# A change to a kernel

A Trainium2 kernel in Tile. Each change is traced through the code before it is run; then its result is given, and at the end why.

## The inputs

From the reference program:

~~~python
D_MODEL = 1024
BATCH = 1
SEQ = 512
DEPTH = 1
DEC_BATCH = 1
DEC_SEQ = 512
PAST_LEN = 128
N_MEM = 256
EPS = 1e-6
S5_WIDTH = D_MODEL // 2
S5_GROUP = 16
S5_GROUPS = S5_WIDTH // S5_GROUP
S5_STATE = 64
DIFF_HEADS = 4
DIFF_DH = D_MODEL // 16
DIFF_VDH = 2 * DIFF_DH
DIFF_QK_WIDTH = 2 * DIFF_HEADS * DIFF_DH
DIFF_WIDTH = DIFF_HEADS * DIFF_VDH
X_HEADS = 4
X_DH = D_MODEL // 8
X_WIDTH = X_HEADS * X_DH
BRANCH_WIDTH = D_MODEL // 2
N_BRANCH = 3
D_FF = -(-8 * D_MODEL // (3 * 256)) * 256
ROPE_THETA = 500000.0
ROPE_DIM = DIFF_DH // 4
Q_BLOCK = 128
IN_SPLITS = (S5_WIDTH,
             S5_WIDTH + DIFF_QK_WIDTH,
             S5_WIDTH + 2 * DIFF_QK_WIDTH,
             S5_WIDTH + 2 * DIFF_QK_WIDTH + DIFF_WIDTH,
             S5_WIDTH + 2 * DIFF_QK_WIDTH + DIFF_WIDTH + X_WIDTH)
IN_COLS = IN_SPLITS[-1] + N_BRANCH * D_MODEL
kernel_name = 'hybrid_s5_diffattn_memory_encoder'
~~~

The reference program's inputs, by name, type and shape:

~~~text
x_prompt: float32 [1, 512, 1024]
x_sample: float32 [1, 512, 1024]
mem_prompt: float32 [1, 256, 1024]
mem_sample: float32 [1, 256, 1024]
norm_mix: float32 [1, 1024]
norm_mem: float32 [1, 1024]
w_in: float32 [1, 1024, 5632]
s5_lambda_re: float32 [1, 2, 32, 64]
s5_lambda_im: float32 [1, 2, 32, 64]
s5_log_step: float32 [1, 2, 32]
s5_b_re: float32 [1, 2, 32, 64, 16]
s5_b_im: float32 [1, 2, 32, 64, 16]
s5_c_re: float32 [1, 2, 32, 16, 64]
s5_c_im: float32 [1, 2, 32, 16, 64]
s5_d: float32 [1, 512]
s5_w_glu: float32 [1, 512, 512]
s5_b_glu: float32 [1, 512]
diff_lambda_q1: float32 [1, 64]
diff_lambda_k1: float32 [1, 64]
diff_lambda_q2: float32 [1, 64]
diff_lambda_k2: float32 [1, 64]
diff_subln: float32 [1, 128]
w_mem_kv: float32 [1, 1024, 1024]
w_up: float32 [1, 3, 512, 1024]
w_out: float32 [1, 1024, 1024]
norm_ffn: float32 [1, 1024]
w_ffn_in: float32 [1, 1024, 5632]
w_ffn_out: float32 [1, 2816, 1024]
norm_final: float32 [1024]
~~~

## The kernel

This version passes the check below. Parts that the changes do not touch are left out, as marked.

~~~python
import math
from contextlib import ExitStack, contextmanager
import numpy as np
import concourse.bass as bass
import concourse.tile as tile
from concourse import mybir
from concourse._compat import with_exitstack
F32 = mybir.dt.float32
F32R = mybir.dt.float32r
I32 = mybir.dt.int32
AF = mybir.ActivationFunctionType
ALU = mybir.AluOpType
AX = mybir.AxisListType
PSUM = bass.MemoryType.PSUM
DRAM = bass.MemoryType.DRAM
P = 128
L = 512
DM = 1024
KD = DM // P
NS = 2
NT = NS * L
EPS = 1e-6
NMEM = 256
FF = 2816
KFF = FF // P
T = 8
NC = L // T
# ... lines 28 to 44 stand in the diff
    wp = ctx.enter_context(tc.tile_pool(name="wp", bufs=2))
    rp = ctx.enter_context(tc.tile_pool(name="rp", bufs=2))
    V.memset(rp.tile([P, 184], F32, name="pad_c", bufs=1), 0.0)
    pools = {}
    def open_tags(es, side=None, **tags):
        for tag, n in tags.items():
            pools[tag] = es.enter_context(tc.tile_pool(name=tag, bufs=n, side=side, reuse_waits="tile"))
    def open_banks(**tags):
        bank_es.close()
        for tag, n in tags.items():
            pools[tag] = bank_es.enter_context(tc.tile_pool(name=tag, bufs=n, space=PSUM, reuse_waits="tile"))
    bank_es = ExitStack()
    open_tags(ctx, ld=4)
    xp_es, phase = ExitStack(), ExitStack()
    open_tags(xp_es, side="right", xp=2 * KD)
    drp = ctx.enter_context(tc.tile_pool(name="drp", bufs=1, space=DRAM))
    def slot(tag, shape=(P, NT), dt=F32, name="sl"):
        return pools[tag].tile(list(shape), dt, tag=tag, name=name)
    def bank(tag="mm"):
        return pools[tag].tile([P, 512], F32, tag=tag, name="bk" + tag)
    def aux():
        return bank("tr")
    ident = cst.tile([P, P], F32, name="ident")
    nc.sync.dma_start(ident, a["ident"])
    vec = cst.tile([P, N_VEC], F32, name="vec")
# ... lines 70 to 72 left out
    V.memset(cst.tile([P, 8], F32, name="pad_l"), 0.0)
    epsc = cst.tile([P, 1], F32, name="epsc")
    S.activation(out=epsc, in_=onec[:, 0:1], func=AF.Copy, scale=EPS)
# ... lines 76 to 78 left out
    def split(hi, lo, src, scale=None):
        if scale is None:
            h = S.copy(hi, src)
            l_ = V.tensor_tensor(out=lo, in0=src, in1=hi.bitcast(F32), op=ALU.subtract)
        else:
            h = S.activation(out=hi, in_=src, func=AF.Copy, scale=scale)
            l_ = V.scalar_tensor_tensor(out=lo, in0=src, scalar=scale, in1=hi.bitcast(F32), op0=ALU.mult, op1=ALU.subtract)
        return h, l_
    last_w = last_s = None
    def weight(src, n=DM, tag=None):
        nonlocal last_w, last_s
        wf = wp.tile([P, DM], F32, tag="wf", name="wf")
        last_w = nc.sync.dma_start(wf[:, :n], src)
        wh, wl = (slot(tag, dt=F32R, name=n_) if tag else wp.tile([P, DM], F32R, tag=n_, name=n_) for n_ in ("wh", "wl"))
        last_s = split(wh[:, :n], wl[:, :n], wf[:, :n])
        return wh, wl
    last_mm = None
    def mm3(outs, wh, wl, xs, k, nk):
        nonlocal last_mm
        ws = slice(k * P, (k + 1) * P)
        for s, (xh, xl) in enumerate(xs):
            PE.matmul(outs[s], wh[:, ws], xh, start=(k == 0), stop=False)
            PE.matmul(outs[s], wh[:, ws], xl, start=False, stop=False)
        for s, (xh, xl) in enumerate(xs):
            last_mm = PE.matmul(outs[s], wl[:, ws], xh, start=False, stop=(k == nk - 1))
    def proj(src, hi, lo, nk=KD, seqs=(0, 1)):
        wh, wl = weight(src, nk * P)
        outs = []
        for s in seqs:
            cs = slice(s * L, (s + 1) * L)
            outs.append(bank())
            for k in range(nk):
                mm3(outs[-1:], wh, wl, [(hi[k][:, cs], lo[k][:, cs])], k, nk)
        return outs
    def sum_sq(acc, x_, first, n=L, eng=PO):
        if first:
            S.square(acc[:, :n], x_)
        else:
            sq = rp.tile([P, L], F32, tag="nsq", name="nsq", bufs=2)
            S.square(sq[:, :n], x_)
            eng.tensor_tensor(out=acc[:, :n], in0=acc[:, :n], in1=sq[:, :n], op=ALU.add)
    def new_acc():
        return rp.tile([P, L], F32, tag="acc", name="acc", bufs=2)
    def rstd(acc, n, nt=4):
        ss = aux()
# ... lines 124 to 132 stand in the diff
            PE.transpose(bc[:, t * P : (t + 1) * P], rs[:, t : t + 1].broadcast_to([P, P]), ident)
        return rs, bc
    open_banks(mm=4, tr=4)
    bD = drp.tile([3, 4, P, NT], F32, name="bD")
    gD = drp.tile([24, P, NT], F32, name="gD")
    mD = drp.tile([4, P, 2, L], F32, name="mD")
    yD = drp.tile([512, T, NS, NC], F32, name="yD")
    uD = drp.tile([512, T, NS, NC], F32, name="uD")
    kx = Ctx()
    kx.__dict__.update(tc=tc, nc=nc, a=a, slot=slot, open_tags=open_tags, aux=aux, drp=drp, ident=ident, vcol=vcol, uD=uD, yD=yD)
    s5 = s5_gen(kx)
    next(s5)
    xh = [slot("xp", dt=F32R, name=f"xh{k}") for k in range(KD)]
    xl = [slot("xp", dt=F32R, name=f"xl{k}") for k in range(KD)]
    mh = [slot("mem", [P, 2, L], F32R, f"mh{i}") for i in range(4)]
    ml = [slot("it" if i else "mem", [P, 2, L], F32R, f"ml{i}") for i in range(4)]
    def mem_part(i):
        mt_ = slot("ld", [P, 2, L], name="mt")
        nc.sync.dma_start(mt_, a["memT"][:, 2 * i : 2 * i + 2, :])
        for j in range(2):
            split(mh[i][:, j, :], ml[i][:, j, :], mt_[:, j, :], scale=vcol("norm_mem", 2 * i + j))
    def sums(src, tag="wb", ss=None, ts=range(4)):
        if ss is None:
            ss = rp.tile([P, 4], F32, tag="ss", name="ss", bufs=3)
        for t in ts:
            tk = slot(tag, [P, DM], name="tk")
            nc.sync.dma_start(tk, src[t])
            S.activation(out=tk, in_=tk, func=AF.Square, accum_out=ss[:, t : t + 1])
        return ss
    xt = [slot("su", [P, KD, L], name="xt0"), [slot("wb", [P, 2, L], name="xt1") for _ in range(4)]]
    xt = [[xt[0][:, k] for k in range(KD)], [xt[1][k // 2][:, k % 2] for k in range(KD)], xt[0], xt[1]]
    def x_load(s, ts=range(4)):
        for i in ts:
            nc.sync.dma_start(xt[2][:, 2 * i : 2 * i + 2] if s == 0 else xt[3][i], a["xT"][s, :, 2 * i : 2 * i + 2, :])
    def x_norm(s, bc, ks):
        cs = slice(s * L, (s + 1) * L)
        for k in ks:
            x_ = xt[s][k]
            V.scalar_tensor_tensor(out=x_, in0=x_, scalar=vcol("norm_mix", k), in1=bc, op0=ALU.mult, op1=ALU.mult)
            S.copy(xh[k][:, cs], x_)
            V.tensor_tensor(out=xl[k][:, cs], in0=x_, in1=xh[k].bitcast(F32)[:, cs], op=ALU.subtract)
    mhk = [mh[i // 2][:, i % 2, :] for i in range(KD)]
    mlk = [ml[i // 2][:, i % 2, :] for i in range(KD)]
    mf = None
    def mem_k(h, w):
        nonlocal mf
        o = aux()
        for i in range(KD):
            mm3([o], *w, [(mhk[i], mlk[i])], i, KD)
        if h % 2 == 0:
            mf = slot("ld", [P, 2, L], name="mf")
        S.copy(mf[:, h % 2], o)
        return mf
    ob = []
    def mem_v(c, w):
        wh, wl = w
        if c == 0:
            ob.extend(bank() for _ in range(4))
        for kk in range(2):
            kt = 2 * c + kk
            wsl = slice(kk * L, kk * L + L)
            for i in range(4):
                tk = slice(i * P, (i + 1) * P)
                PE.matmul(ob[i], mhk[kt][:, tk], wh[:, wsl], start=(kt == 0), stop=False)
                PE.matmul(ob[i], mhk[kt][:, tk], wl[:, wsl], start=False, stop=False)
                PE.matmul(ob[i], mlk[kt][:, tk], wh[:, wsl], start=False, stop=(kt == KD - 1))
    def queued():
        return tc.issue_after(last_w.ins)
    @contextmanager
    def yielding(sp):
        with tc.issue_after(sp[0].ins), tc.issue_after(sp[1].ins):
            yield
    mem_part(0)
    mw = [weight(a["w_mk"][0])]
    for i in range(1, 4):
        mem_part(i)
    mw.append(weight(a["w_mk"][1]))
    with queued():
        next(s5)
        ss0 = sums(a["xN"][0], ts=range(3))
    mem_k(0, mw[0])
    mw.append(weight(a["w_mk"][2]))
    with queued():
        sums(a["xN"][0], ss=ss0, ts=(3,))
        x_load(0, range(2))
    mf0 = mem_k(1, mw[1])
    mw.append(weight(a["w_mk"][3]))
    with queued():
        x_load(0, range(2, 4))
        ss1 = sums(a["xN"][1], ts=range(1))
    _, bc = factor(ss0, DM)
# ... lines 224 to 235 left out
    with yielding(last_s):
        x_norm(0, bc, range(6, 8))
        _, bc = factor(ss1, DM)
        x_norm(1, bc, range(2))
    mem_v(0, mw[4])
    mw.append(weight(a["w_mv"][2]))
    with yielding(last_s):
        x_norm(1, bc, range(2, 6))
    s5_from = last_s
    mem_v(1, mw[5])
    mw.append(weight(a["w_mv"][3]))
# ... lines 247 to 249 left out
    with yielding(last_s):
        x_norm(1, bc, range(6, 8))
    mem_v(2, mw[6])
    mem_v(3, mw[7])
    for s in range(NS):
        mf = slot("ld", [P, 2, L], name="mf")
        for j in range(2):
            S.copy(mf[:, j], ob[2 * s + j])
        nc.sync.dma_start(mD[2 + s], mf)
    uw = [weight(a["w_in"][t]) for t in range(2)]
    with tc.issue_after(s5_from[0].ins):
        next(s5)
    def x_of(k, s):
        return xh[k][:, s * L : (s + 1) * L], xl[k][:, s * L : (s + 1) * L]
    for t2 in range(2):
        if t2:
            uw = [weight(a["w_in"][2 + t]) for t in range(2)]
        us = [slot("ld", [P, T, NS, NC], name="ut") for _ in range(2)]
        for s in range(NS):
            for t in range(2):
                o = bank()
                for k in range(KD):
                    mm3([o], *uw[t], [x_of(k, s)], k, KD)
                S.copy(us[t][:, :, s, :], o.rearrange("p (j c) -> p j c", c=NC))
        for t in range(2):
            nc.sync.dma_start(uD[(2 * t2 + t) * P : (2 * t2 + t + 1) * P], us[t])
    todo = iter(range(24))
    def behind():
        return tc.issue_after(last_mm.ins)
    def gates(n):
        for _ in range(n):
            t = next(todo)
            o = proj(a["w_in"][20 + t], xh, xl)
            gt = slot("ld", name="gt")
            for s in range(NS):
                cs = slice(s * L, (s + 1) * L)
                S.activation(out=gt[:, cs], in_=o[s], func=AF.Tanh, scale=0.5)
            nc.sync.dma_start(gD[t], gt)
    next(s5)
    gates(NG[0])
    next(s5)
    gates(NG[1])
    with behind():
        next(s5)
    next(s5, None)
    open_tags(phase, zt=2, zy=4, zs=8)
# ... lines 296 to 298 left out
    for t in range(4):
        ut, yt = slot("zt", [P, T, NS, NC], name="zu"), slot("zy", [P, T, NS, NC], name="zy")
        nc.sync.dma_start(ut, uD[t * P : (t + 1) * P])
        nc.sync.dma_start(yt, yD[t * P : (t + 1) * P])
        V.scalar_tensor_tensor(out=yt, in0=ut, scalar=vcol("s5_d", t), in1=yt, op0=ALU.mult, op1=ALU.add)
        S.square(ut, yt)
        V.tensor_scalar(out=ut, in0=ut, scalar1=0.044715, scalar2=1.0, op0=ALU.mult, op1=ALU.add)
        V.tensor_tensor(out=ut, in0=ut, in1=yt, op=ALU.mult)
        S.activation(out=ut, in_=ut, func=AF.Tanh, scale=math.sqrt(2.0 / math.pi))
        V.scalar_tensor_tensor(out=yt, in0=ut, scalar=1.0, in1=yt, op0=ALU.add, op1=ALU.mult)
        for s in range(NS):
            split(*(z_[t][:, s * L : (s + 1) * L].rearrange("p (j c) -> p j c", j=T) for z_ in (zh, zl)), yt[:, :, s, :], scale=0.5)
        zs.append(yt)
    gates(NG[2])
    with behind():
        mrs = cst.tile([P, 4], F32, name="mrs")
        mbc = cst.tile([P, L], F32, name="mbc")
        rs_, bc = factor(sums(a["memN"], "ld"), DM)
        V.tensor_copy(mrs, rs_)
        S.copy(mbc, bc)
    bh = rp.tile([P, 4], F32, tag="bh", name="bh")
    V.tensor_scalar_mul(bh, vec[:, VEC["s5_b_glu"][0] : VEC["s5_b_glu"][0] + 4], 0.5)
    for t in range(4):
        o = proj(a["w_glu"][t], zh, zl, 4)
        sg = slot("zt", name="sg")
        for s in range(NS):
            S.activation(out=sg[:, s * L : (s + 1) * L], in_=o[s], func=AF.Tanh, scale=0.5, bias=bh[:, t : t + 1])
        for s in range(NS):
            g_ = sg[:, s * L : (s + 1) * L].rearrange("p (j c) -> p j c", j=T)
# ... lines 328 to 341 stand in the diff
    ves, mes = ExitStack(), ExitStack()
    open_tags(ves, v=4)
    open_tags(phase, mkv=8)
    lp = mes.enter_context(tc.tile_pool(name="lam", bufs=1, reuse_waits="tile"))
    lv = lp.tile([P, 4, 64], F32, tag="lv", name="lv", bufs=1)
    nc.sync.dma_start(lv, a["lamv"])
    V.tensor_tensor(out=lv[:, 0:2, :], in0=lv[:, 0:2, :], in1=lv[:, 2:4, :], op=ALU.mult)
    ld = lp.tile([P, 2], F32, tag="ld", name="ld", bufs=1)
    V.tensor_reduce(out=ld, in_=lv[:, 0:2, :], axis=AX.X, op=ALU.add)
    le = exp_small(nc, lp, ld, 2)
    nlam = cst.tile([P, 1], F32, name="nlam")
    V.tensor_scalar(out=nlam, in0=le[:, 1:2], scalar1=1.0, scalar2=-LAMBDA_INIT, op0=ALU.mult, op1=ALU.add)
    V.tensor_tensor(out=nlam, in0=nlam, in1=le[:, 0:1], op=ALU.subtract)
    g04 = cst.tile([P, 1], F32, name="g04")
    V.tensor_scalar_mul(g04, vcol("diff_subln"), 0.5 * (1.0 - LAMBDA_INIT))
    mkh, mkl, mvh, mvl = [], [], [], []
    for i in range(4):
        th, tl = slot("mkv", [P, 2, L], F32R, "mkvh"), slot("mkv", [P, 2, L], F32R, "mkvl")
        mt_ = slot("ld", [P, 2, L], name="mt")
        nc.sync.dma_start(mt_, mD[i])
        if i < 2:
            V.tensor_tensor(out=mt_, in0=mt_, in1=mbc.unsqueeze(1).broadcast_to([P, 2, L]), op=ALU.mult)
            split(th, tl, mt_)
        else:
            for j in range(2):
                split(th[:, j], tl[:, j], mt_[:, j], scale=mrs[:, 2 * i - 4 + j : 2 * i - 3 + j])
        if i < 2:
            mkh += [th[:, 0], th[:, 1]]
            mkl += [tl[:, 0], tl[:, 1]]
        else:
            mvh.append(th)
            mvl.append(tl)
    mes.close()
    open_banks(mm=2, sc=3, tr=2, oo=1)
    open_tags(phase, xT=4)
    xa = phase.enter_context(tc.tile_pool(name="xa", bufs=2, reuse_waits="tile"))
    xcol = phase.enter_context(tc.tile_pool(name="xcol", bufs=2, reuse_waits="tile"))
    res_ = ExitStack()
    rpp = res_.enter_context(tc.tile_pool(name="rope", bufs=1, side="right", reuse_waits="tile"))
    rope = []
    for nm in ("c", "s"):
# ... lines 383 to 433 stand in the diff
                PE.matmul(oo, mvh[s][:, j, hs], pTh[:, j, :], start=(j == 0), stop=False)
                PE.matmul(oo, mvh[s][:, j, hs], pTl[:, j, :], start=False, stop=False)
                PE.matmul(oo, mvl[s][:, j, hs], pTh[:, j, :], start=False, stop=(j == 1))
# ... lines 437 to 459 stand in the diff
                if is_q:
                    S.activation(out=m_[own, cs], in_=t1[own], func=AF.Copy, scale=0.125)
                    V.scalar_tensor_tensor(out=m_[other, cs], in0=t1[own], scalar=0.125, in1=m_[own, cs].bitcast(F32),
                                           op0=ALU.mult, op1=ALU.subtract)
                else:
                    S.copy(m_[own, cs], t1[own])
# ... lines 466 to 513 stand in the diff
        bh_ = [slot(tags[t], [P, NT], F32R, f"yh{t}") for t in range(4)]
        bl_ = [slot(tags[t], [P, NT], F32R, f"yl{t}") for t in range(4)]
        for t in range(4):
            yt = slot("ld", name="yt")
# ... lines 518 to 575 stand in the diff
    open_tags(tes, side="right", th0=2, tl0=2)
    ses = ExitStack()
    open_tags(ses, side="right", x1=4, xr=2, ts=1)
    x1D = drp.tile([KD, P, NT], F32, name="x1D")
    x1 = {}
    accs = [new_acc() for _ in range(NS)]
    def out_tile(m, s, w):
        cs = slice(s * L, (s + 1) * L)
        xr = slot("xr", [P, L], name="xr")
        nc.sync.dma_start(xr, a["xT"][s, :, m, :])
        ps = bank()
        for k in range(KD):
            mm3([ps], w[0], w[1], [(mgh[k][:, cs], mgl[k][:, cs])], k, KD)
        V.tensor_tensor(out=x1[m][:, cs], in0=ps, in1=xr, op=ALU.add)
        nc.sync.dma_start(x1D[m, :, cs], x1[m][:, cs])
        sum_sq(accs[s], x1[m][:, cs], m == 0)
    def operands(i):
        xa_, xb_ = x1[i], x1[i + 4]
        S.activation(out=xa_, in_=xa_, func=AF.Copy, scale=vcol("norm_ffn", i))
        V.tensor_scalar_mul(xb_, xb_, vcol("norm_ffn", i + 4))
        b11, b12, b21, b22 = xa_[:, 0:L], xa_[:, L:NT], xb_[:, 0:L], xb_[:, L:NT]
        t_ = slot("ts", [P, 4, L], name="ts")
        V.tensor_tensor(out=t_[:, 0], in0=b12, in1=b11, op=ALU.subtract)
        PO.tensor_tensor(out=t_[:, 2], in0=b22, in1=b12, op=ALU.subtract)
        V.tensor_tensor(out=t_[:, 1], in0=b22, in1=t_[:, 0], op=ALU.subtract)
        V.tensor_tensor(out=t_[:, 3], in0=b21, in1=t_[:, 1], op=ALU.subtract)
        j = i // 2
        th, tl = slot(f"th{j}", [P, 7, L], F32R, "th"), slot(f"tl{j}", [P, 7, L], F32R, "tl")
        split(th[:, 0], tl[:, 0], b11)
        split(th[:, 1:3].rearrange("p a n -> p (a n)"), tl[:, 1:3].rearrange("p a n -> p (a n)"), xb_)
        split(th[:, 3:5], tl[:, 3:5], t_[:, 0:2])
        split(th[:, 5:7], tl[:, 5:7], t_[:, 2:4])
        return th, tl
    H = 4 * P
    def weights4(i):
        a1, a2 = (wp.tile([P, DM], F32, tag="wf", name="wf") for _ in range(2))
        nc.sync.dma_start(a1, a["w_fg"][i])
        nc.sync.dma_start(a2, a["w_fu"][i])
        res = {}
        def sp(pool, src, sfx, *names):
            n = len(names) * H
            wh, wl = (pool.tile([P, DM], F32R, tag=t_ + sfx, name=t_, bufs=2) for t_ in ("wh", "wl"))
            split(wh[:, :n], wl[:, :n], src)
            for j, nm in enumerate(names):
                res[nm] = (wh[:, j * H : (j + 1) * H], wl[:, j * H : (j + 1) * H])
        sp(wp, a1, "", "A11", "A12")
        sp(wp, a2[:, H:], "", "A22")
        yield res
        s12, s34 = (slot("ws", name="ws") for _ in range(2))
        PO.tensor_tensor(out=s12[:, :H], in0=a2[:, :H], in1=a2[:, H:], op=ALU.add)
        PO.tensor_tensor(out=s12[:, H:], in0=s12[:, :H], in1=a1[:, :H], op=ALU.subtract)
        PO.tensor_tensor(out=s34[:, H:], in0=a1[:, H:], in1=s12[:, H:], op=ALU.subtract)
        PO.tensor_tensor(out=s34[:, :H], in0=a1[:, :H], in1=a2[:, :H], op=ALU.subtract)
        yield
        sp(ap2, s12, "s", "S1", "S2")
        sp(ap2, s34, "s", "S3", "S4")
        yield
    ops = []
    for i in range(3):
        for m in (i, i + 4):
            x1[m] = slot("x1", name=f"x1_{m}")
            w = weight(a["w_out"][m])
            for s in range(NS):
                out_tile(m, s, w)
        if i < 2:
            ops.append(operands(i))
    x1[3], x1[7] = slot("x1", name="x1_3"), slot("x1", name="x1_7")
    ws = [weight(a["w_out"][m]) for m in (3, 7)]
    for s in range(NS):
        for m, w in zip((3, 7), ws):
            out_tile(m, s, w)
    phase.close()
    open_tags(phase, th1=2, tl1=2, ws=2)
    w0 = weights4(0)
    res0 = next(w0)
    next(w0)
    ops.append(operands(2))
    ops.append(operands(3))
    ses.close()
    ap2 = phase.enter_context(tc.tile_pool(name="ffn", bufs=1, reuse_waits="tile"))
    next(w0)
    aD = [drp.tile([P, NT], F32, name=f"aD{i}") for i in range(KFF)]
    def product(ps, w, o, ks=range(4)):
        wh, wl = w
        for k in ks:
            th, tl = ops[k]
            ws_ = slice(k * P, (k + 1) * P)
            PE.matmul(ps, wh[:, ws_], th[:, o], start=(k == 0), stop=False)
            PE.matmul(ps, wh[:, ws_], tl[:, o], start=False, stop=False)
            PE.matmul(ps, wl[:, ws_], th[:, o], start=False, stop=(k == 3))
    SEVEN = (("A11", 0), ("S2", 4), ("A12", 1), ("S3", 5), ("S1", 3), ("A22", 6), ("S4", 2))
    def products(i, w):
        if i == 0:
            ps = [bank() for _ in range(6)]
# ... lines 670 to 674 left out
            last = bank()
            product(last, w["S4"], 2)
            yield last
        elif i == KFF - 1:
            ps = [bank() for _ in range(6)] + [aux()]
# ... lines 680 to 683 left out
        else:
            for nm, o in SEVEN:
                p_ = bank()
                product(p_, w[nm], o)
                yield p_
    for i in range(KFF):
# ... lines 690 to 695 left out
        def summed(tag, p_, other, bufs=1):
# ... lines 697 to 699 left out
        ps = products(i, w)
        p0 = next(ps)
        if i == 0:
            for s in range(NS):
                _, bc = rstd(accs[s], DM)
# ... lines 705 to 716 left out
        for s, gf, up in ((0, gf0, up0), (1, gf1, up1)):
            cs = slice(s * L, (s + 1) * L)
# ... lines 719 to 726 left out
    open_tags(phase, yo=4)
    aes = ExitStack()
    open_tags(aes, side="right", aa=14, ab=14)
    y, y2 = [], []
    def final(acc, c0, n):
        cs = slice(c0, c0 + n)
        _, bc = rstd(acc, DM, n // P)
# ... lines 734 to 739 left out
    for bi, nb in enumerate(FBLK):
# ... lines 741 to 748 left out
        last, kept = bi == len(FBLK) - 1, {}
        for parts in (((0, L),), ((L, L // 2),), ((L + L // 2, L // 2),)) if last else (((0, L), (L, L)),):
            acc = new_acc() if last else None
            for m in range(KD):
# ... lines 753 to 761 left out
                if not last:
                    wh, wl = weight(wsrc, nb * P)
                elif m in kept:
                    wh, wl = kept[m]
# ... lines 766 to 790 left out
def exp_small(nc, pool, x, n):
    V = nc.vector
# ... lines 793 to 795 left out
    V.tensor_scalar(out=xc, in0=x, scalar1=-87.0, scalar2=88.0, op0=ALU.max, op1=ALU.min)
    V.tensor_scalar(out=t, in0=xc, scalar1=1.4426950408889634, scalar2=ROUND + 127.0, op0=ALU.mult, op1=ALU.add)
    V.tensor_scalar(out=k, in0=t, scalar1=-(ROUND + 127.0), scalar2=None, op0=ALU.add)
    V.scalar_tensor_tensor(out=f, in0=k, scalar=-0.693359375, in1=xc, op0=ALU.mult, op1=ALU.add)
    V.scalar_tensor_tensor(out=f, in0=k, scalar=2.12194440e-4, in1=f, op0=ALU.mult, op1=ALU.add)
    cs = [1.0 / math.factorial(i) for i in range(1, 9)]
    V.tensor_scalar_mul(p, f, cs[7])
    for i in range(6, -1, -1):
        V.scalar_tensor_tensor(out=p, in0=p, scalar=cs[i], in1=f, op0=ALU.add, op1=ALU.mult)
    V.tensor_scalar(out=k.bitcast(I32), in0=t.bitcast(I32), scalar1=23, scalar2=None, op0=ALU.logical_shift_left)
    V.scalar_tensor_tensor(out=p, in0=p, scalar=1.0, in1=k, op0=ALU.add, op1=ALU.mult)
    V.tensor_scalar(out=t, in0=x, scalar1=-87.34, scalar2=None, op0=ALU.is_ge)
    V.tensor_tensor(out=p, in0=p, in1=t, op=ALU.mult)
    return p
def s5_gen(k):
    tc, nc, a, slot, aux, drp, ident = k.tc, k.nc, k.a, k.slot, k.aux, k.drp, k.ident
    V, S, PO, PE = nc.vector, nc.scalar, nc.gpsimd, nc.tensor
    st, pre, rt = ExitStack(), ExitStack(), ExitStack()
    k.open_tags(st, su=1)
    sp = st.enter_context(tc.tile_pool(name="s5", bufs=1, reuse_waits="tile"))
    cp = rt.enter_context(tc.tile_pool(name="s5c", bufs=1, side="right", reuse_waits="tile"))
    V.memset(cp.tile([P, 64], F32, name="pad_s"), 0.0)
    k.open_tags(rt, side="right", it=3, wb=6)
    k.open_tags(pre, mem=5)
    pp = pre.enter_context(tc.tile_pool(name="s5p", bufs=1, reuse_waits="tile"))
# ... lines 821 to 832 left out
    def sm(nm, n=G):
# ... lines 834 to 836 left out
    V.tensor_tensor(out=ea, in0=lr, in1=step, op=ALU.mult)
    V.tensor_tensor(out=th, in0=li, in1=step, op=ALU.mult)
    V.tensor_scalar(out=ea, in0=ea, scalar1=-87.0, scalar2=1.0 / 128.0, op0=ALU.max, op1=ALU.mult)
# ... lines 840 to 842 left out
        V.scalar_tensor_tensor(out=E, in0=E, scalar=1.0 / math.factorial(i), in1=ea, op0=ALU.add, op1=ALU.mult)
    for i in range(7):
        V.scalar_tensor_tensor(out=E, in0=E, scalar=2.0, in1=E, op0=ALU.add, op1=ALU.mult)
    n_, hh = sm("n_"), sm("hh")
    V.tensor_scalar(out=n_, in0=th, scalar1=1.0 / (2.0 * math.pi), scalar2=ROUND, op0=ALU.mult, op1=ALU.add)
    V.tensor_scalar(out=n_, in0=n_, scalar1=-ROUND, scalar2=None, op0=ALU.add)
# ... lines 849 to 851 left out
    V.scalar_tensor_tensor(out=hh, in0=n_, scalar=-c1, in1=th, op0=ALU.mult, op1=ALU.add)
    V.scalar_tensor_tensor(out=hh, in0=n_, scalar=-c2, in1=hh, op0=ALU.mult, op1=ALU.add)
    V.scalar_tensor_tensor(out=hh, in0=n_, scalar=-c3, in1=hh, op0=ALU.mult, op1=ALU.add)
    V.tensor_scalar_mul(hh, hh, 0.5)
    h2, sh, ch = sm("h2"), sm("sh"), sm("ch")
    V.tensor_tensor(out=h2, in0=hh, in1=hh, op=ALU.mult)
    sc = [(-1.0) ** i / math.factorial(2 * i + 1) for i in range(8)]
# ... lines 859 to 862 left out
        V.scalar_tensor_tensor(out=sh, in0=sh, scalar=sc[i], in1=h2, op0=ALU.add, op1=ALU.mult)
        V.scalar_tensor_tensor(out=ch, in0=ch, scalar=cc[i], in1=h2, op0=ALU.add, op1=ALU.mult)
    V.scalar_tensor_tensor(out=sh, in0=sh, scalar=1.0, in1=hh, op0=ALU.add, op1=ALU.mult)
    V.tensor_scalar(out=ch, in0=ch, scalar1=1.0, scalar2=None, op0=ALU.add)
    sn, cm = sm("sn"), sm("cm")
    V.scalar_tensor_tensor(out=sn, in0=sh, scalar=2.0, in1=ch, op0=ALU.mult, op1=ALU.mult)
    V.scalar_tensor_tensor(out=cm, in0=sh, scalar=-2.0, in1=sh, op0=ALU.mult, op1=ALU.mult)
# ... lines 870 to 874 left out
    V.tensor_scalar(out=cp1, in0=cm, scalar1=1.0, scalar2=None, op0=ALU.add)
    V.scalar_tensor_tensor(out=pr[:, 1, :], in0=E, scalar=1.0, in1=cp1, op0=ALU.add, op1=ALU.mult)
    V.scalar_tensor_tensor(out=pi[:, 1, :], in0=E, scalar=1.0, in1=sn, op0=ALU.add, op1=ALU.mult)
    def cmul(eng, outr, outi, ar, ai, br, bi, t1, t2):
        eng.tensor_tensor(out=t1, in0=ar, in1=br, op=ALU.mult)
        eng.tensor_tensor(out=t2, in0=ai, in1=bi, op=ALU.mult)
        eng.tensor_tensor(out=outr, in0=t1, in1=t2, op=ALU.subtract)
        eng.tensor_tensor(out=t1, in0=ar, in1=bi, op=ALU.mult)
        eng.tensor_tensor(out=t2, in0=ai, in1=br, op=ALU.mult)
        eng.tensor_tensor(out=outi, in0=t1, in1=t2, op=ALU.add)
# ... lines 885 to 893 left out
    V.tensor_tensor(out=mr, in0=E, in1=cp1, op=ALU.mult)
    V.tensor_tensor(out=mr, in0=mr, in1=cm, op=ALU.add)
    V.tensor_tensor(out=dn, in0=lr, in1=lr, op=ALU.mult)
    V.tensor_tensor(out=gi, in0=li, in1=li, op=ALU.mult)
    V.tensor_tensor(out=dn, in0=dn, in1=gi, op=ALU.add)
    V.reciprocal(dn, dn)
    cmul(V, gi, gr, pi[:, 1, :], mr, lr, li, ta[:, :G], tb[:, :G])
    V.tensor_tensor(out=gr, in0=gr, in1=dn, op=ALU.mult)
    V.tensor_tensor(out=gi, in0=gi, in1=dn, op=ALU.mult)
# ... lines 903 to 909 left out
    for (q_, x_, s_) in ((qr, xr_, pr), (qi, xi_, pi)):
# ... lines 911 to 926 left out
    def cprod(tag, ar, ai, xr, xi, sub):
        tiles = [slot(tag, [P, 8, 8 if sub else 9, 16], name=n_) for n_ in ("cxr", "cxi")]
        for o_, x1, x2, op in ((tiles[0], ar, ai, ALU.subtract if sub else ALU.add), (tiles[1], ai, ar, ALU.add if sub else ALU.subtract)):
            o_ = o_[:, :, 0:8, :]
            t1 = slot(tag, sh4, name="ct1")
# ... lines 932 to 935 left out
    def input_weights(o):
        res = []
        for w_ in cprod("it", by_group(b_r, o), by_group(b_i, o), by_token(qr, o), by_token(qi, o), True):
            w_ = w_.rearrange("p g e h -> p (g e h)")
            t_ = slot("wb", [P, 8 * P], name="wb")
            for g4 in range(2):
                tr = aux()
# ... lines 943 to 949 left out
    gD = drp.tile([G, 16, 15, 16], F32, name="gD5")
# ... lines 951 to 988 left out
    ss = st.enter_context(tc.tile_pool(name="s5s", bufs=1, reuse_waits="tile"))
    st_t = ss.tile([P, 2, G, NS, NC], F32, name="st")
    PO.memset(st_t[:, :, :, :, 0:1], 0.0)
    for o in range(4):
        for ri, w_ in enumerate(wbs[o]):
            for g4 in range(2):
                ps = aux()
# ... lines 996 to 1009 left out
    for i in range(2, NC):
        p_ = sp.tile([P, 2, G * NS], F32, tag="p_", name="p_")
        q_ = sp.tile([P, 2, G * NS], F32, tag="q_", name="q_")
        V.tensor_tensor(out=p_, in0=sv[:, :, :, i - 1], in1=l8rv, op=ALU.mult)
        V.tensor_tensor(out=q_, in0=sv[:, ::-1, :, i - 1], in1=l8iv, op=ALU.mult)
        V.tensor_tensor(out=p_, in0=p_, in1=sv[:, :, :, i], op=ALU.add)
        V.tensor_tensor(out=sv[:, :, :, i], in0=p_, in1=q_, op=ALU.add)
    yield
    rt.close()
    k.open_tags(rt, side="right", x2=2, ow=6, sy=2)
    yv = k.yD.rearrange("(g h) j s c -> j h g (s c)", h=16)
    for o in range(4):
# ... lines 1022 to 1034 left out
        for g4 in range(2):
            ps = aux()
# ... lines 1037 to 1078 left out
    a["w_in"] = _mtiles(w)
# ... lines 1080 to 1084 left out
    a["w_up"] = np.stack([_mtiles(i["w_up"][0, n]) for n in range(3)])
# ... lines 1086 to 1101 left out
    for nm in ("re", "im"):
# ... lines 1103 to 1121 left out
~~~

## The check

Each version is built for the chip and then run in the instruction-level simulator with its race detector on. The run must end, and the outputs must be finite and agree with the reference within bounds. A version can fail by a data race, a semaphore race, a deadlock, NaN or inf, wrong values, a read of memory that it has not written, or a refusal by the build. The simulator fills memory that was never written with NaN and refuses most reads of bytes that still belong to an earlier tile. Tile gives a tile its slot at its first write; tiles of one tag take their slots in the order in which the code first writes them, while other ready work may be reordered; a deadlock over slots is found when the kernel is built.

## Change 1, to the kernel above

~~~diff
--- before.py
+++ after.py
@@ -28,17 +28,24 @@
 G = 32
 FBLK = (3, 5, 7, 7)
 NG = (7, 5, 7)
-NG_X = ((0, 0), (0, 0), (0, 0), (1, 0))
-NG_D = ((0, 0, 1, 1), (0, 0, 0, 0), (0, 0, 1, 1))
-NM = (0, 3, 4)
-VPOS = (6, 8)
 ROUND = 12582912.0
 class Ctx:
     pass
+class InOrder:
+    def __init__(self, tc, eng):
+        self.tc, self.eng, self.on = tc, eng, False
+    def put(self, ins):
+        if self.on:
+            self.tc.keep_in_program_order(ins)
+        return ins
+    def matmul(self, *args, **kw):
+        return self.put(self.eng.matmul(*args, **kw))
+    def transpose(self, *args, **kw):
+        return self.put(self.eng.transpose(*args, **kw))
 @with_exitstack
 def encoder(ctx: ExitStack, tc: tile.TileContext, a, out):
     nc = tc.nc
-    V, S, PO, PE = nc.vector, nc.scalar, nc.gpsimd, nc.tensor
+    V, S, PO, PE = nc.vector, nc.scalar, nc.gpsimd, InOrder(tc, nc.tensor)
     cst = ctx.enter_context(tc.tile_pool(name="cst", bufs=1))
     edge = ctx.enter_context(tc.tile_pool(name="edge", bufs=1, side="right"))
     V.memset(edge.tile([P, 248], F32, name="pad_r"), 0.0)
@@ -124,9 +131,9 @@
         for t in range(nt):
             PE.matmul(ss[:, t : t + 1], acc[:, t * P : (t + 1) * P], onec[:, 0:1], start=(t == 0), stop=(t == nt - 1))
         return factor(ss, n, nt)
-    def factor(ss, n, nt=4):
+    def factor(ss, n, nt=4, bias=epsc):
         rs = rp.tile([P, 4], F32, tag="rs", name="rs", bufs=4)
-        S.activation(out=rs[:, :nt], in_=ss[:, :nt], func=AF.Sqrt, scale=1.0 / n, bias=epsc)
+        S.activation(out=rs[:, :nt], in_=ss[:, :nt], func=AF.Sqrt, scale=1.0 / n, bias=bias)
         V.reciprocal(rs[:, :nt], rs[:, :nt])
         bc = aux()
         for t in range(nt):
@@ -328,14 +335,16 @@
             V.scalar_tensor_tensor(out=g_, in0=g_, scalar=1.0, in1=zs[t][:, :, s, :], op0=ALU.add, op1=ALU.mult)
         nc.sync.dma_start(bD[0, t], sg)
     phase.close()
-    def softmax_parts(pool, col, sc, n, scale, nm):
+    def softmax_parts(pool, col, sc, n, scale, nm, sums=None, bufs=2):
         nb = col.tile([P, 1], F32, tag=nm + "nb", name="nb")
         V.tensor_reduce(out=nb, in_=sc, axis=AX.X, op=ALU.max, negate=True)
         if scale != 1.0:
             V.tensor_scalar_mul(nb, nb, scale)
-        e = pool.tile([P, n], F32, tag=nm + "e", name="e")
-        sm = col.tile([P, 1], F32, tag=nm + "s", name="sm")
+        e = pool.tile([P, n], F32, tag=nm + "e", name="e", bufs=bufs)
+        sm = col.tile([P, 1], F32, tag=nm + "s", name="sm") if sums is None else sums
         S.activation(out=e, in_=sc, func=AF.Exp, bias=nb, scale=scale, accum_out=sm)
+        if sums is not None:
+            return e, sm
         r = col.tile([P, 1], F32, tag=nm + "r", name="r")
         V.reciprocal(r, sm)
         return e, r
@@ -383,51 +392,103 @@
         r_ = rpp.tile([P, L], F32, tag=f"r{nm}", name=f"r{nm}")
         nc.sync.dma_start(r_, a["rope_" + nm])
         rope.append(r_)
-    def v_half(hf):
+    queue = []
+    owed = 0
+    def fill(n):
+        nonlocal owed
+        owed += n
+        while owed > 0 and queue:
+            r = next(queue[0], None)
+            if r is None:
+                queue.pop(0)
+            else:
+                owed -= r
+        if not queue:
+            owed = 0
+    def finish(g):
+        while any(g is g_ for g_ in queue):
+            fill(1)
+    def units(src, hi, lo, use, nk=KD):
+        wh, wl = weight(src, nk * P)
+        for s in range(NS):
+            cs = slice(s * L, (s + 1) * L)
+            o = bank()
+            for k in range(nk):
+                mm3([o], wh, wl, [(hi[k][:, cs], lo[k][:, cs])], k, nk)
+                if k == nk - 1:
+                    use(s, o)
+                if k % 2 == 1:
+                    yield 6
+    def gate_units():
+        t = next(todo)
+        gt = slot("ld", name="gt")
+        def use(s, o):
+            S.activation(out=gt[:, s * L : (s + 1) * L], in_=o, func=AF.Tanh, scale=0.5)
+        yield from units(a["w_in"][20 + t], xh, xl, use)
+        nc.sync.dma_start(gD[t], gt)
+    def v_units(hf, res):
         ws = [weight(a["w_v"][hf, c]) for c in range(2)]
-        res = []
         for s in range(NS):
-            ob = [bank(), bank()]
-            for kt in range(KD):
-                wh, wl = ws[kt // 4]
-                wsl = slice(kt % 4 * 256, kt % 4 * 256 + 256)
-                for i in range(4):
-                    dst = ob[i // 2][:, (i % 2) * 256 : (i % 2) * 256 + 256]
-                    tk = slice(s * L + i * P, s * L + (i + 1) * P)
-                    PE.matmul(dst, xh[kt][:, tk], wh[:, wsl], start=(kt == 0 and i % 2 == 0), stop=False)
-                    PE.matmul(dst, xh[kt][:, tk], wl[:, wsl], start=False, stop=False)
-                    PE.matmul(dst, xl[kt][:, tk], wh[:, wsl], start=False, stop=(kt == KD - 1 and i % 2 == 1))
             vh, vl = (slot("v2" if hf == 1 and s == 0 else "v", [P, 4, 256], F32R, n_) for n_ in ("vh", "vl"))
-            for t in range(4):
-                split(vh[:, t, :], vl[:, t, :], ob[t // 2][:, (t % 2) * 256 : (t % 2) * 256 + 256])
+            for i2 in range(2):
+                ob = bank()
+                for kt in range(KD):
+                    wh, wl = ws[kt // 4]
+                    wsl = slice(kt % 4 * 256, kt % 4 * 256 + 256)
+                    for i in range(2):
+                        dst = ob[:, i * 256 : i * 256 + 256]
+                        tk = slice(s * L + (2 * i2 + i) * P, s * L + (2 * i2 + i + 1) * P)
+                        PE.matmul(dst, xh[kt][:, tk], wh[:, wsl], start=(kt == 0 and i == 0), stop=False)
+                        PE.matmul(dst, xh[kt][:, tk], wl[:, wsl], start=False, stop=False)
+                        PE.matmul(dst, xl[kt][:, tk], wh[:, wsl], start=False, stop=(kt == KD - 1 and i == 1))
+                    if kt == KD - 1:
+                        split(*(v_[:, 2 * i2 : 2 * i2 + 2, :].rearrange("p t n -> p (t n)") for v_ in (vh, vl)), ob)
+                    if kt % 2 == 1:
+                        yield 6
             res.append((vh, vl))
-        return res
-    for h in range(4):
-        o = proj(a["w_in"][16 + h], xh, xl)
-        qs = []
-        for s in range(NS):
-            qh, ql = (xa.tile([P, L], F32R, tag=n_, name=n_, bufs=3) for n_ in ("qh", "ql"))
-            split(qh, ql, o[s])
-            qs.append((qh, ql))
-        for s in range(NS):
-            if 2 * h + s == VPOS[0]:
-                vv = v_half(0)
+    qs = {}
+    def xq_units(h):
+        def use(s, o):
+            qs[h, s] = tuple(xa.tile([P, L], F32R, tag=n_, name=n_, bufs=3) for n_ in ("qh", "ql"))
+            split(*qs[h, s], o)
+        return units(a["w_in"][16 + h], xh, xl, use)
+    v0, v1, dq0 = [], [], {}
+    for _ in xq_units(0):
+        pass
+    xq = {h: xq_units(h) for h in range(1, 4)}
+    queue += [xq[1], gate_units(), xq[2], xq[3], v_units(0, v0), units(a["w_in"][4], xh, xl, dq0.__setitem__)]
+    PE.on = True
+    steps = [(h, s, lt) for h in range(4) for s in range(NS) for lt in range(4)]
+    es, pT = {}, {}
+    AHEAD = 2
+    for i in range(-AHEAD, len(steps) + 1):
+        if i + AHEAD < len(steps):
+            h, s, lt = steps[i + AHEAD]
+            if h and s == lt == 0:
+                finish(xq[h])
             ms = slice(s * NMEM, (s + 1) * NMEM)
-            pTh = slot("xT", [P, 2, L], F32R, "xpTh")
-            pTl = slot("xT", [P, 2, L], F32R, "xpTl")
-            for lt in range(4):
-                qh, ql = (q_[:, lt * P : (lt + 1) * P] for q_ in qs[s])
-                sc = bank("sc")
-                PE.matmul(sc[:, :NMEM], qh, mkh[h][:, ms], start=True, stop=False)
-                PE.matmul(sc[:, :NMEM], qh, mkl[h][:, ms], start=False, stop=False)
-                PE.matmul(sc[:, :NMEM], ql, mkh[h][:, ms], start=False, stop=True)
-                e, r = softmax_parts(xa, xcol, sc[:, :NMEM], NMEM, P ** -0.5, "x")
-                V.tensor_scalar_mul(e, e, r)
-                tr = aux()
-                for j in range(2):
-                    PE.transpose(tr[:, j * P : (j + 1) * P], e[:, j * P : (j + 1) * P], ident)
-                split(pTh[:, :, lt * P : (lt + 1) * P], pTl[:, :, lt * P : (lt + 1) * P],
-                      tr[:, : 2 * P].rearrange("p (j q) -> p j q", j=2))
+            qh, ql = (q_[:, lt * P : (lt + 1) * P] for q_ in qs[h, s])
+            sc = bank("sc")
+            PE.matmul(sc[:, :NMEM], qh, mkh[h][:, ms], start=True, stop=False)
+            PE.matmul(sc[:, :NMEM], qh, mkl[h][:, ms], start=False, stop=False)
+            PE.matmul(sc[:, :NMEM], ql, mkh[h][:, ms], start=False, stop=True)
+            e, r = softmax_parts(xa, xcol, sc[:, :NMEM], NMEM, P ** -0.5, "x", bufs=3)
+            V.tensor_scalar_mul(e, e, r)
+            es[i + AHEAD] = e
+        fill(5)
+        if 0 <= i < len(steps):
+            h, s, lt = steps[i]
+            if lt == 0:
+                pT[h, s] = tuple(slot("xT", [P, 2, L], F32R, n_) for n_ in ("xpTh", "xpTl"))
+            e = es.pop(i)
+            tr = aux()
+            for j in range(2):
+                PE.transpose(tr[:, j * P : (j + 1) * P], e[:, j * P : (j + 1) * P], ident)
+            split(*(p_[:, :, lt * P : (lt + 1) * P] for p_ in pT[h, s]), tr[:, : 2 * P].rearrange("p (j q) -> p j q", j=2))
+        fill(5)
+        if i > 0 and steps[i - 1][2] == 3:
+            h, s, _ = steps[i - 1]
+            pTh, pTl = pT.pop((h, s))
             oo = bank("oo")
             hs = slice(h * P, (h + 1) * P)
             for j in range(2):
@@ -437,23 +498,23 @@
             osb = xa.tile([P, L], F32, tag="osb", name="xosb", bufs=1)
             S.copy(osb, oo)
             nc.sync.dma_start(bD[2, h, :, s * L : (s + 1) * L], osb)
-            gates(NG_X[h][s])
+    while queue:
+        fill(6)
     phase.close()
-    open_tags(phase, v2=2, qk=8, pT=4)
+    open_tags(phase, v2=2, qk=12, pT=4)
     ap_ = phase.enter_context(tc.tile_pool(name="att", bufs=2, reuse_waits="tile"))
     acol = phase.enter_context(tc.tile_pool(name="acol", bufs=2, reuse_waits="tile"))
     mask = [(i + 8) if i < 8 else (i - 8 if i < 16 else i) for i in range(32)]
     LO, HI = slice(0, 64), slice(64, P)
-    def qk_tile(mt, is_q):
-        o = proj(a["w_in"][mt], xh, xl)
+    def rotated(is_q):
         m0, m1 = (slot("qk", [P, NT], F32R, n_) for n_ in ("m0", "m1"))
         kl = (None, None) if is_q else tuple(slot("qk", [P, NT], F32R, n_) for n_ in ("l0", "l1"))
-        for s in range(NS):
+        def use(s, o):
             cs = slice(s * L, (s + 1) * L)
             t1 = ap_.tile([P, L], F32, tag="t1", name="t1", bufs=1)
-            V.tensor_tensor(out=t1, in0=o[s], in1=rope[0], op=ALU.mult)
+            V.tensor_tensor(out=t1, in0=o, in1=rope[0], op=ALU.mult)
             t2 = ap_.tile([P, L], F32, tag="t2", name="t2", bufs=1)
-            V.stream_shuffle(t2, o[s], mask)
+            V.stream_shuffle(t2, o, mask)
             PO.tensor_tensor(out=t2, in0=t2, in1=rope[1], op=ALU.mult)
             PO.tensor_tensor(out=t1, in0=t1, in1=t2, op=ALU.add)
             for m_, l_, own, other in ((m0, kl[0], LO, HI), (m1, kl[1], HI, LO)):
@@ -466,48 +527,11 @@
                     nc.sync.dma_start(m_[other, cs].bitcast(F32), m_[own, cs].bitcast(F32))
                     V.tensor_tensor(out=l_[own, cs], in0=t1[own], in1=m_[own, cs].bitcast(F32), op=ALU.subtract)
                     nc.sync.dma_start(l_[other, cs].bitcast(F32), l_[own, cs].bitcast(F32))
-        return (m0, m1) if is_q else (m0, m1, *kl)
-    def attend(h, s, q, kk, v):
-        cs = slice(s * L, (s + 1) * L)
-        oo = bank("oo")
-        vs = slice((h % 2) * P, (h % 2) * P + P)
-        vh, vl = v
-        for qh in range(2):
-            pH = slot("pT", [P, 4, 2 * P], F32R, "pH")
-            pL = slot("pT", [P, 4, 2 * P], F32R, "pL")
-            for q2 in range(2):
-                q0 = s * L + (2 * qh + q2) * P
-                er = []
-                for mp in range(2):
-                    sc = bank("sc")
-                    PE.matmul(sc, q[mp][:, q0 : q0 + P], kk[mp][:, cs], start=True, stop=False)
-                    PE.matmul(sc, q[mp][:, q0 : q0 + P], kk[2 + mp][:, cs], start=False, stop=True)
-                    er.append(softmax_parts(ap_, acol, sc, L, 1.0, f"d{mp}"))
-                (e0, r0), (e1, r1) = er
-                V.tensor_tensor(out=r1, in0=r1, in1=nlam, op=ALU.mult)
-                V.tensor_scalar_mul(e0, e0, r0)
-                V.scalar_tensor_tensor(out=e0, in0=e1, scalar=r1, in1=e0, op0=ALU.mult, op1=ALU.add)
-                tr = aux()
-                for j in range(4):
-                    PE.transpose(tr[:, j * P : (j + 1) * P], e0[:, j * P : (j + 1) * P], ident)
-                split(pH[:, :, q2 * P : (q2 + 1) * P], pL[:, :, q2 * P : (q2 + 1) * P], tr.rearrange("p (j q) -> p j q", j=4))
-            od = oo[:, qh * 2 * P : (qh + 1) * 2 * P]
-            for j in range(4):
-                PE.matmul(od, vh[:, j, vs], pH[:, j, :], start=(j == 0), stop=False)
-                PE.matmul(od, vh[:, j, vs], pL[:, j, :], start=False, stop=False)
-                PE.matmul(od, vl[:, j, vs], pH[:, j, :], start=False, stop=(j == 3))
-        osb = rp.tile([P, L], F32, tag="nsq", name="osb", bufs=2)
-        S.copy(osb, oo)
-        tr = aux()
-        ss = rp.tile([P, 4], F32, tag="ss", name="ss", bufs=3)
-        for t in range(4):
-            PE.transpose(tr[:, t * P : (t + 1) * P], osb[:, t * P : (t + 1) * P], ident)
-        sq = new_acc()
-        for t in range(4):
-            S.activation(out=sq[:, t * P : (t + 1) * P], in_=tr[:, t * P : (t + 1) * P], func=AF.Square, accum_out=ss[:, t : t + 1])
-        _, bc = factor(ss, P)
-        V.scalar_tensor_tensor(out=osb, in0=osb, scalar=g04, in1=bc, op0=ALU.mult, op1=ALU.mult)
-        nc.sync.dma_start(bD[1, h, :, cs], osb)
+        return ((m0, m1) if is_q else (m0, m1, *kl)), use
+    qk = {}
+    def qk_units(h, is_q):
+        qk[h, is_q], use = rotated(is_q)
+        yield from units(a["w_in"][(4 if is_q else 8) + h], xh, xl, use)
     mg = [None] * KD
     mgh, mgl = [None] * KD, [None] * KD
     def merge_in(n, tags="yyyy"):
@@ -518,58 +542,137 @@
             nc.sync.dma_start(yt, bD[n, t])
             split(bh_[t], bl_[t], yt, scale=(0.125, None, 0.5)[n])
         return bh_, bl_
-    def merge(n, b, ms, first=False, last=False):
-        for m in ms:
-            gt = slot("ld", name="gl")
-            nc.sync.dma_start(gt, gD[n * KD + m])
-            o = proj(a["w_up"][n, m], *b, 4)
-            if first:
-                mg[m] = slot("mg", name=f"mg{m}")
-            for s in range(NS):
-                cs = slice(s * L, (s + 1) * L)
-                dst = mg[m] if first else gt
-                V.scalar_tensor_tensor(out=dst[:, cs], in0=gt[:, cs], scalar=1.0, in1=o[s], op0=ALU.add, op1=ALU.mult)
-            if not first:
-                PO.tensor_tensor(out=mg[m], in0=mg[m], in1=gt, op=ALU.add)
-            if last:
-                mgh[m] = slot("ms", [P, NT], F32R, f"mgh{m}")
-                mgl[m] = slot("ms", [P, NT], F32R, f"mgl{m}")
-                split(mgh[m], mgl[m], mg[m])
+    def merge_units(n, b, m, first=False, last=False):
+        gt = slot("ld", name="gl")
+        nc.sync.dma_start(gt, gD[n * KD + m])
+        if first:
+            mg[m] = slot("mg", name=f"mg{m}")
+        def use(s, o):
+            cs = slice(s * L, (s + 1) * L)
+            dst = mg[m] if first else gt
+            V.scalar_tensor_tensor(out=dst[:, cs], in0=gt[:, cs], scalar=1.0, in1=o, op0=ALU.add, op1=ALU.mult)
+        yield from units(a["w_up"][n, m], *b, use, 4)
+        if not first:
+            PO.tensor_tensor(out=mg[m], in0=mg[m], in1=gt, op=ALU.add)
+        if last:
+            mgh[m] = slot("ms", [P, NT], F32R, f"mgh{m}")
+            mgl[m] = slot("ms", [P, NT], F32R, f"mgl{m}")
+            split(mgh[m], mgl[m], mg[m])
     mes = ExitStack()
-    v1 = None
-    for h in range(4):
-        if h == 2:
-            vv = v1 or v_half(1)
-        q = qk_tile(4 + h, True)
-        if h < 3:
-            gates(NG_D[h][0])
-        kk = qk_tile(8 + h, False)
-        if h == 3:
-            res_.close()
-            xp_es.close()
-            open_tags(mes, side="right", mg=8, y=8)
-            b0 = merge_in(0)
-        for s in range(NS):
-            if 2 * h + s == VPOS[1]:
-                v1 = v_half(1)
-            if h == 3:
-                merge(0, b0, range(NM[s], NM[s + 1]), first=True)
-            else:
-                gates(NG_D[h][1 + s])
-            attend(h, s, q, kk, vv[s])
-        if h < 3:
-            gates(NG_D[h][3])
-        else:
-            merge(0, b0, range(NM[2], KD), first=True)
-    b2 = merge_in(2)
-    merge(2, b2, range(KD))
+    b0 = []
+    def merges():
+        res_.close()
+        xp_es.close()
+        open_tags(mes, side="right", mg=8, y=8)
+        for m in range(KD):
+            if m == 4:
+                b2 = merge_in(2)
+            yield from merge_units(0, b0[0], m, first=True)
+        for m in range(KD):
+            yield from merge_units(2, b2, m)
+    qk[0, True], use = rotated(True)
+    for s in range(NS):
+        use(s, dq0[s])
+    for _ in qk_units(0, False):
+        pass
+    for _ in gate_units():
+        pass
+    dk = {h: qk_units(h, False) for h in range(1, 4)}
+    v1_ = v_units(1, v1)
+    queue += [qk_units(1, True), dk[1], v1_, qk_units(2, True), dk[2], qk_units(3, True), dk[3], gate_units(), gate_units(), merges()]
+    s0, ss, osb = {}, {}, {}
+    def score(i):
+        h, s, qt = steps[i]
+        cs = slice(s * L, (s + 1) * L)
+        if h and s == qt == 0:
+            finish(dk[h])
+        if qt == 0:
+            s0[h, s] = acol.tile([P, 4], F32, tag="s0", name="s0", bufs=3)
+        q, kk, er = qk[h, True], qk[h, False], []
+        q0 = s * L + qt * P
+        for mp in range(2):
+            sc = bank("sc")
+            PE.matmul(sc, q[mp][:, q0 : q0 + P], kk[mp][:, cs], start=True, stop=False)
+            PE.matmul(sc, q[mp][:, q0 : q0 + P], kk[2 + mp][:, cs], start=False, stop=True)
+            er.append(softmax_parts(ap_, acol, sc, L, 1.0, f"d{mp}", None if mp else s0[h, s][:, qt : qt + 1]))
+        (e0, sm0), (e1, r1) = er
+        V.scalar_tensor_tensor(out=r1, in0=r1, scalar=nlam, in1=sm0, op0=ALU.mult, op1=ALU.mult)
+        V.scalar_tensor_tensor(out=e0, in0=e1, scalar=r1, in1=e0, op0=ALU.mult, op1=ALU.add)
+        es[i] = e0
+    def turn(i):
+        h, s, qt = steps[i]
+        if qt % 2 == 0:
+            pT[h, s] = tuple(slot("pT", [P, 4, 2 * P], F32R, n_) for n_ in ("pH", "pL"))
+        e0 = es.pop(i)
+        tr = aux()
+        for j in range(4):
+            PE.transpose(tr[:, j * P : (j + 1) * P], e0[:, j * P : (j + 1) * P], ident)
+        ps = slice(qt % 2 * P, qt % 2 * P + P)
+        split(*(p_[:, :, ps] for p_ in pT[h, s]), tr.rearrange("p (j q) -> p j q", j=4))
+    def outputs(i):
+        h, s, qt = steps[i]
+        if h == 2 and s == qt - 1 == 0:
+            finish(v1_)
+        vh, vl = (v1 if h >= 2 else v0)[s]
+        vs = slice((h % 2) * P, (h % 2) * P + P)
+        pH, pL = pT[h, s]
+        if qt == 1:
+            osb[h, s] = bank("oo")
+        od = osb[h, s][:, qt // 2 * 2 * P : (qt // 2 + 1) * 2 * P]
+        for j in range(4):
+            PE.matmul(od, vh[:, j, vs], pH[:, j, :], start=(j == 0), stop=False)
+            PE.matmul(od, vh[:, j, vs], pL[:, j, :], start=False, stop=False)
+            PE.matmul(od, vl[:, j, vs], pH[:, j, :], start=False, stop=(j == 3))
+        if qt == 3:
+            o_ = rp.tile([P, L], F32, tag="nsq", name="osb", bufs=2)
+            S.copy(o_, osb[h, s])
+            osb[h, s] = o_
+    def squares(i):
+        h, s, _ = steps[i]
+        tr = aux()
+        ss[h, s] = rp.tile([P, 4], F32, tag="ss", name="ss", bufs=3)
+        for t in range(4):
+            PE.transpose(tr[:, t * P : (t + 1) * P], osb[h, s][:, t * P : (t + 1) * P], ident)
+        sq = new_acc()
+        for t in range(4):
+            S.activation(out=sq[:, t * P : (t + 1) * P], in_=tr[:, t * P : (t + 1) * P], func=AF.Square,
+                         accum_out=ss[h, s][:, t : t + 1])
+        V.scalar_tensor_tensor(out=s0[h, s], in0=s0[h, s], scalar=EPS * P, in1=s0[h, s], op0=ALU.mult, op1=ALU.mult)
+        V.tensor_tensor(out=ss[h, s], in0=ss[h, s], in1=s0[h, s], op=ALU.add)
+    def normed(i):
+        h, s, _ = steps[i]
+        _, bc = factor(ss[h, s], P, bias=0.0)
+        V.scalar_tensor_tensor(out=osb[h, s], in0=osb[h, s], scalar=g04, in1=bc, op0=ALU.mult, op1=ALU.mult)
+        nc.sync.dma_start(bD[1, h, :, s * L : (s + 1) * L], osb[h, s])
+    n = len(steps)
+    for i in range(-1, n + 3):
+        if i + 1 < n:
+            score(i + 1)
+        if i == 22:
+            b0.append(merge_in(0, ["qk", "qk", "qk", "v"]))
+        if i > 2 and steps[i - 3][2] == 3:
+            normed(i - 3)
+        fill(10)
+        if 0 <= i < n:
+            turn(i)
+        if 0 < i <= n and steps[i - 1][2] % 2:
+            outputs(i - 1)
+        fill(10)
+        if 1 < i <= n + 1 and steps[i - 2][2] == 3:
+            squares(i - 2)
+    while queue:
+        fill(6)
+    PE.on = False
     phase.close()
     ves.close()
     open_banks(mm=6, tr=2)
     open_tags(phase, ms=16)
     ves = ExitStack()
     open_tags(ves, z=6)
-    merge(1, merge_in(1, "zzzy"), range(KD), last=True)
+    b1 = merge_in(1, "zzzy")
+    for m in range(KD):
+        for _ in merge_units(1, b1, m, last=True):
+            pass
     mes.close()
     ves.close()
     tes = ExitStack()
~~~

### Trace

1. Hunks in order.
 - Constants: `NG_X`, `NG_D`, `NM` and `VPOS` go. `InOrder` wraps TensorE and calls `tc.keep_in_program_order` while `PE.on`.
 - `factor` gains `bias`; `softmax_parts` gains `sums` and `bufs`.
 - Cross-attention becomes a stepped loop fed by `queue`/`fill`. It touches `mm`, `sc`, `tr`, `oo`, tags `xT`, `qh`, `ql`, `xe` (3 buffers), `v` and `ld`.
 - `qk` goes from 8 to 12 slots.
 - Differential attention becomes `score`/`turn`/`outputs`/`squares`/`normed`, with a new tag `s0`.
 - Merges become generators; `merge_in(0, ["qk","qk","qk","v"])` runs at i == 22.

2. `factor(..., bias=epsc)`: the default is evaluated at the `def`, after `epsc` is written by `S.activation(out=epsc, ...)`. `bias=0.0` is an immediate. The Trainium skill on ScalarE allows immediate scale and bias. Closed.

3. Scaling in `score`. The old result is e0/s0 + nlam·e1/s1. The new one is e0 + (nlam·s0/s1)·e1, which is s0 times the old. The output is thus s0 times larger, and the mean square needs eps·s0². `squares` adds `EPS * P * s0 * s0` to the sum, and `factor` divides by P. Query t·128+p sits at `s0[p, t]`, the same place as `ss[p, t]` after the transposes. The algebra closes.

4. Cross loop, AHEAD = 2. At i = -2 step 0 is scored, and at i = 0 `es.pop(0)` is turned. Three `e` tiles are alive (i, i+1, i+2), matching `bufs=3`. `qh`/`ql` have 3 slots. Head h owns two of each, and the next head's second tile needs the slot of (h, 0).
 - xq[1] costs 48. Its first split comes at 24 and its second at 48.
 - Each iteration adds 10, so the second split is emitted near i = 2. Step (0,0,3) is scored at i = 1.
 - Later heads start after xq[1] and the gate: xq[2] starts at 96, and its first split at 120 (i ≈ 9) needs slot (1,0). That slot was last scored at step 11, at i = 9 before the fills. The overshoot of a few matmuls does not move it earlier.
 Closed.

5. Space for the second phase is added per partition. Live pools are `wp`, `rp`, `ld`, `v` and `rope`, plus `xp`, because `xp_es.close()` runs only inside `merges()`.
 - wp: wf, wh, wl × 2 × 4096 = 24576.
 - rp: pad 736, nsq 4096, acc 4096 = 8928. Running total 33504.
 - ld: 4 × 4096 = 16384 → 49888.
 - xp: 16 × 4096 = 65536 → 115424.
 - v: 4 × 4096 = 16384 → 131808.
 - rope: 2 × 2048 = 4096 → 135904.
 - v2: 2 × 4096 = 8192 → 144096.
 - qk: 12 × 4096 = 49152 → 193248.
 - pT: 4 × 4096 = 16384 → 209632.
 - att: t1 and t2 4096, d0e and d1e 2 × 2 × 2048 = 8192 → 221920.
 - cst: ident 512, mbc 2048; edge 992 → 225472, with `vec` and the small columns still unadded.

6. The Trainium skill's SBUF page gives 224 KiB active less 16 KiB of descriptor scratch, about 208 KiB = 212992 bytes. The sum is at least 12480 bytes above that. With 8 `qk` slots the same sum is 209088, which fits and leaves under 4 KiB for the small tiles.

7. Is anything of 12 KiB released that was held before? `phase.close()` frees `xT`, `mkv`, `xa` and `xcol` in both versions. `v2`, `pT` and the att tags keep their sizes. `xp` cannot be gone, since `qk_units` reads `xh` and `xl` for all heads. The overflow of step 5 stands. If the scratch were not reserved, 229376 bytes would hold the 225472, so the later steps still matter.

8. `v` slots in the differential queue. v0 fills all four `v` slots. `v_units(1)` puts s = 0 in `v2` and s = 1 in `v`, so its vh/vl wait for v0[0]. `outputs` uses v0 for h < 2, so v0[0] is last read by head 1, s = 0, at `outputs(11)`, in iteration i = 12.

9. Queue position: q1 ends at 48, k1 at 96, v1 at 192. The first split of v1 s = 1 falls at 168. After iteration i the fills total 20(i+2), so 168 is reached at i = 7. The second bank's split is at 192, at the first fill of i = 8 (190). The second fill (200) starts q2, whose `bank()` is a third `mm` bank out of two.

10. That q2 matmul waits for the split of the v1 bank. The split waits for v0[0], which waits for the `oo` matmuls of i = 12. Those matmuls are later in TensorE order, which `PE.on = True` fixes through `keep_in_program_order`. The cycle closes, so if the pools fitted, the build would end in a slot deadlock.

11. `qk` reuse. q3 starts at 288 (i = 13) and takes slots that q1 and k1 held. Its first write is at 312, at i = 14, after `score(15)` at the top of that iteration. `merge_in(0)` at i = 22 follows `score(23)`, the last reader of q2 and k2. Both close.

12. Gates. `NG` gives 7+5+7 = 19. The old code added 1 from `NG_X` and 2+0+2 from `NG_D`, making 24. The new code has one in the first queue, one direct and two in the second queue, so 23 in all. `todo` never yields 23, and `merge_units(2, b2, 7)` reads `gD[23]`, which nobody wrote. This is a third fault, met only when the kernel runs.

13. Ranking. The SBUF overflow depends only on pool sizes and is met when the attention pools are laid out, before scheduling. The slot deadlock of steps 8 to 10 comes next, at scheduling. The unwritten `gD[23]` comes last, in simulation. The forecast is a build refusal for lack of SBUF space, with the deadlock as the alternative if the scratch is not taken from the 224 KiB.

Verdict before the run: the build refuses it (chance of passing: 2 in 100).

### Result

The version deadlocked.

~~~text
DeadlockException: Deadlock detected!
Tile vh_5592 (needed by I-5685, InstTensorCopy from kernel.py::88) is waiting for a slot of tag 'v' of pool 'v' (bufs=4); all of that tag's slots are held by vh_4328, vh_4534, vl_4329, vl_4535.
Tile bkmm_5795 (needed by I-5796, InstMatmult from kernel.py::42) is waiting for a slot of tag 'mm' of pool 'mm' (bufs=2); all of that tag's slots are held by bkmm_5594, bkmm_5687.
Tile wf_6506 (needed by I-6507, InstDMACopy from kernel.py::98) is waiting for a slot of tag 'wf' (without tag= or offset=, a tile's tag is its name) of pool 'wp' (bufs=2); all of that tag's slots are held by wf_6133, wf_6311.
Tile wh_6135 (needed by I-6137, InstTensorCopy from kernel.py::88) is waiting for a slot of tag 'wh' (without tag= or offset=, a tile's tag is its name) of pool 'wp' (bufs=2); all of that tag's slots are held by wh_5791, wh_5981.
If the tiles on a line above must be live at the same time, raise bufs= for their tag or give some of them another tag.
  line 1221, in kernel: with tile.TileContext(nc, schedule_with_timeline_sim=True) as tc:
~~~

## Trying a fix

Steps 8 to 10 found it: `vh_5592` is the `v` tile of `v_units(1, v1)`, blocked by the four v0 tiles, and `bkmm_5795` is q2's third `mm` bank, blocked by `bkmm_5594` and `bkmm_5687`. `v1_` must come after `outputs(11)`. Step 12's missing gate is mended too.

~~~diff
--- before.py
+++ after.py
@@ -576,9 +576,10 @@
     for _ in qk_units(0, False):
         pass
-    for _ in gate_units():
-        pass
+    for _ in range(2):
+        for _ in gate_units():
+            pass
     dk = {h: qk_units(h, False) for h in range(1, 4)}
     v1_ = v_units(1, v1)
-    queue += [qk_units(1, True), dk[1], v1_, qk_units(2, True), dk[2], qk_units(3, True), dk[3], gate_units(), gate_units(), merges()]
+    queue += [qk_units(1, True), dk[1], gate_units(), qk_units(2, True), dk[2], v1_, qk_units(3, True), dk[3], gate_units(), merges()]
     s0, ss, osb = {}, {}, {}
     def score(i):
@@ -603,5 +604,5 @@
         h, s, qt = steps[i]
         if qt % 2 == 0:
-            pT[h, s] = tuple(slot("pT", [P, 4, 2 * P], F32R, n_) for n_ in ("pH", "pL"))
+            pT[i // 2] = tuple(slot("pT", [P, 4, 2 * P], F32R, n_) for n_ in ("pH", "pL"))
         e0 = es.pop(i)
         tr = aux()
@@ -609,5 +610,5 @@
             PE.transpose(tr[:, j * P : (j + 1) * P], e0[:, j * P : (j + 1) * P], ident)
         ps = slice(qt % 2 * P, qt % 2 * P + P)
-        split(*(p_[:, :, ps] for p_ in pT[h, s]), tr.rearrange("p (j q) -> p j q", j=4))
+        split(*(p_[:, :, ps] for p_ in pT[i // 2]), tr.rearrange("p (j q) -> p j q", j=4))
     def outputs(i):
         h, s, qt = steps[i]
@@ -616,5 +617,5 @@
         vh, vl = (v1 if h >= 2 else v0)[s]
         vs = slice((h % 2) * P, (h % 2) * P + P)
-        pH, pL = pT[h, s]
+        pH, pL = pT[i // 2]
         if qt == 1:
             osb[h, s] = bank("oo")
~~~

v1 now spans 240 to 336: its first `v` split falls at 312, i = 14, after `outputs(11)`. q2's first write, at 168, follows `score(7)`; merges still start at 480, and 24 gates run. A hidden fault is mended: `turn(i)` at qt 2 replaced `pT[h, s]` before `outputs(i - 1)` read it; `i // 2` keeps the pairs apart within four slots. The space total is unchanged. Left-out lines and races remain the risk. Chance of passing: 77 in 100.

The patched version passed the check.

The patched version passed the check; it was not run on a chip. The reordered queue cures the slot cycle. The second direct gate and the `pT` keys were tested only together with it. "`v1_` must come after `outputs(11)`" is too strong: it still starts at 240, in i = 11. What has to follow `outputs(11)` is the first matmul that needs a bank held by a waiting `v` split; the patch puts even the first `v` split after it. `bkmm_5795` is q2's first bank, not its third: it is the third `mm` bank counted from `bkmm_5594`. The stepped loops stay; the added gate is not interleaved, as it could be in `queue`.

## Why change 1 failed

The rule comes from the code and the message: a queue kept in order cannot reach the reader that frees a slot when an earlier matmul waits on that slot, here through a bank whose split waits for the slot. Before the change, `v_half(1)` was emitted at `h == 2`, after both `attend` calls of head 1, and TensorE's order was not forced.

The code holds a second fault: `turn(i)` at qt = 2 rebinds `pT[h, s]`, and only then does `outputs(i - 1)` read it. The old `attend` read `pH` and `pL` before it made the next pair.

On a chip. The build stops while the instructions are being ordered, so no program exists and nothing reaches a chip.

On a chip. The build stops while the instructions are being ordered, so no program exists and nothing reaches a chip.

The trace in hindsight. Steps 8 to 10 found the reported cycle. Step 6 went wrong, and step 13 ranked it first: it took "about 208 KiB = 212992 bytes" as the build's limit. The message shows the build getting as far as slots, and the patched version passes with the same pools and `qk=12`, so the sum set against that limit and this build disagree. Step 7 is wrong where it says that the overflow stands, though it grants that 229376 bytes would hold the sum.

Step 4 names the wrong slot: with three slots (2,0) takes that of (0,1), and (2,1) that of (1,0). Both are free in time. Its "Closed" also passes over (3,1), which takes the slot of (2,0): that split is emitted at i = 16, before step 19 is scored at i = 17. It does no harm, because no matmul between them needs the bank that the split holds.

No step saw the second fault, by which the first product would read the second pair's tiles, half unwritten. No run of the failing version reached this; the patched one keys by `i // 2`.

Step 12 holds by count, 23 gates against 24, but no run reached it; the patched version makes the 24th with a second direct `gate_units()`.

To carry over. When work is queued under a forced TensorE order, compare the iteration of each tile's first write with that of the last reader of the slot it takes, and, where the write comes first, check that no matmul between them waits on that write, directly or, as here, through a bank that the waiting write holds. A dictionary entry rebound in a software pipeline needs the same comparison with its delayed reader.
